# A change to a kernel

A Trainium2 kernel in raw Bass. Each change is traced through the code before it is run; then its result is given, and at the end why.

## The inputs

From the reference program:

~~~python
D_MODEL = 2048
BATCH = 1
SEQ = 256
DEPTH = 2
FFN_HIDDEN = ((8 * D_MODEL + 3 * 256 - 1) // (3 * 256)) * 256
SC_WIDTH = D_MODEL // 2
SC_KERNEL = 3
DN_HEADS = 8
DN_HEAD_DIM = 128
DN_WIDTH = DN_HEADS * DN_HEAD_DIM
DN_CONV = 4
DN_CHUNK = 64
HY_WIDTHS = [SC_WIDTH, SC_WIDTH, SC_WIDTH, 3 * DN_WIDTH, DN_WIDTH, DN_HEADS, DN_HEADS]
HY_COLS = sum(HY_WIDTHS)
NSA_HEADS = 16
NSA_KV_HEADS = 4
NSA_HEAD_DIM = 128
NSA_KV_WIDTH = NSA_KV_HEADS * NSA_HEAD_DIM
CMP_BLOCK = 32
CMP_STRIDE = 16
CMP_HIDDEN = 2 * NSA_HEAD_DIM
SEL_BLOCK = 64
N_SELECT = 16
WINDOW = 512
SEL_Q_BLOCK = 16
WIN_Q_BLOCK = 128
NSA_WIDTHS = [NSA_HEADS * NSA_HEAD_DIM] + [NSA_KV_WIDTH] * 6 + [3 * NSA_HEADS]
NSA_COLS = sum(NSA_WIDTHS)
ATTN_SCALE = NSA_HEAD_DIM ** -0.5
ROPE_THETA = 10000.0
LN_EPS = 1e-5
NORM_EPS = 1e-6
NEG_INF = -1e30
DEEPNORM_ALPHA = (2 * DEPTH) ** 0.25
DEEPNORM_BETA = (8 * DEPTH) ** -0.25
N_EVEN = (DEPTH + 1) // 2
N_ODD = DEPTH // 2
~~~

The reference program's inputs, by name, type and shape:

~~~text
x: float32 [1, 256, 2048]
positions: int32 [1, 256]
ln_mix_g: float32 [2, 2048]
ln_mix_b: float32 [2, 2048]
ln_ffn_g: float32 [2, 2048]
ln_ffn_b: float32 [2, 2048]
ffn_w_in: float32 [2, 2048, 11264]
ffn_w_out: float32 [2, 5632, 2048]
hy_w_in: float32 [1, 2048, 7184]
sc_conv_w: float32 [1, 3, 1024]
dn_conv_w: float32 [1, 4, 3072]
dn_a_log: float32 [1, 8]
dn_dt_bias: float32 [1, 8]
dn_norm_w: float32 [1, 128]
hy_w_out: float32 [1, 2048, 2048]
nsa_w_in: float32 [1, 2048, 5168]
cmp_pos_k: float32 [1, 32, 128]
cmp_w1_k: float32 [1, 4096, 256]
cmp_w2_k: float32 [1, 256, 128]
cmp_pos_v: float32 [1, 32, 128]
cmp_w1_v: float32 [1, 4096, 256]
cmp_w2_v: float32 [1, 256, 128]
nsa_w_out: float32 [1, 2048, 2048]
~~~

## The kernel

This version passes the check below. Parts that the changes do not touch are left out, as marked.

~~~python
from contextlib import ExitStack
import numpy as np
import concourse.bass as bass
from concourse import mybir
F32 = mybir.dt.float32
F32R = mybir.dt.float32r
I32 = mybir.dt.int32
ALU = mybir.AluOpType
ACT = mybir.ActivationFunctionType
AX = mybir.AxisListType
ds = bass.ds
P = 128
D = 2048
KT = D // P
SEQ = 256
NT = SEQ // P
DEPTH = 2
FFN = ((8 * D + 3 * 256 - 1) // (3 * 256)) * 256
FT = FFN // P
CH = 512
# ... lines 21 to 23 left out
NH, NG = 16, 4
HPG = NH // NG
DH = 128
CMPB, STRIDE = 32, 16
NCMP = SEQ // STRIDE - CMPB // STRIDE + 1
NCG = NCMP * NG
CMPH = 2 * DH
# ... lines 31 to 33 left out
SCALE = DH ** -0.5
# ... lines 35 to 41 left out
BLOCKS = (1, 2, 4, 8, 16, 32, 64)
def at(c, i=None, per=0):
    return c if i is None else i * per + c
class Plan:
    def __init__(self):
# ... lines 47 to 55 stand in the diff
            s, c = s + slabs, c + chunks
def trunk(nc, x_in, positions, ln_mix_g, ln_mix_b, ln_ffn_g, ln_ffn_b, ffn_w_in, ffn_w_out,
          hy_w_in, sc_conv_w, dn_conv_w, dn_a_log, dn_dt_bias, dn_norm_w, hy_w_out,
          nsa_w_in, cmp_pos_k, cmp_w1_k, cmp_w2_k, cmp_pos_v, cmp_w1_v, cmp_w2_v, nsa_w_out,
          inv_freq, ln_by_feature, end_positions, out, stop=None):
    plan = Plan()
    S, C = plan.slab, plan.chunk
    ctx = ExitStack()
    with ctx:
# ... lines 65 to 67 left out
        def sb(name, shape, dt=F32, offset=None):
            size = 4 * int(np.prod(shape[1:]))
            if offset is None:
# ... lines 71 to 76 left out
        xt_hi = sb("xt_hi", [P, KT, SEQ], F32R)
        xt_lo = sb("xt_lo", [P, KT, SEQ], F32R)
        x = sb("x", [P, NT, D])
        a_hi = sb("a_hi", [P, 4, SEQ], F32R)
        a_lo = sb("a_lo", [P, 4, SEQ], F32R)
        big_at = place[0]
        big = sb("big", [P, 12288])
        yt = sb("yt", [P, KT, SEQ])
# ... lines 85 to 87 left out
        ones = sb("ones", [P, P])
# ... lines 89 to 99 left out
        sm = sb("sm", [P, 16, 16])
        misc_w = sb("misc_w", [P, 136])
# ... lines 102 to 122 left out
        ba_out = gb_flat[:, 0:SEQ]
# ... lines 124 to 130 left out
        gates_out = ksT[:, 0, 0, :]
# ... lines 132 to 141 left out
        posT = part(2 * CMPB, "p (b l) -> p b l", b=2)
# ... lines 143 to 150 left out
        angle = yt_flat[:, 2048:2240].rearrange("p (a n) -> p a n", a=3)
        turns = yt_flat[:, 2240:2432].rearrange("p (a n) -> p a n", a=3)
# ... lines 153 to 158 left out
        gates = sm[:, 8:14, :].rearrange("p a b -> p (a b)").rearrange("p (t n) -> p t n", t=NT)
        blk_n, blk_w = CMPB * NCG, CMPB * NCG + P - NCG
        blk_at = (gb_at, big_at)
        blk_hi = [sb(f"blk_hi{b}", [P, blk_w], F32R, offset=blk_at[b]) for b in range(2)]
        blk_lo = [sb(f"blk_lo{b}", [P, blk_w], F32R, offset=blk_at[b] + 4 * D) for b in range(2)]
# ... lines 164 to 170 left out
        pair_free = [sem(f"pair_free{n}") for n in range(2)]
        sp_ready = [sem(f"sp_ready{n}") for n in range(4)]
        sp_free = [sem(f"sp_free{n}") for n in range(4)]
        x_in_sem, small_in, nsa_in = sem("x_in_sem"), sem("small_in"), sem("nsa_in")
        gb_in, out_done = sem("gb_in"), sem("out_done")
        consts, pool_chain, x_scaled = sem("consts"), sem("pool_chain"), sem("x_scaled")
        dve, act_done = sem("dve"), sem("act_done")
        var_ready, std_ready, nmr_ready, x_normed = sem("var_ready"), sem("std_ready"), sem("nmr_ready"), sem("x_normed")
        xt_hi_ready, xt_lo_ready = sem("xt_hi_ready"), sem("xt_lo_ready")
# ... lines 180 to 194 left out
        uses([("ba",)])
# ... lines 196 to 214 left out
        uses([("ffn", 0, n) for n in range(2 * FFN // CH)])
        uses([("xT", 2, u) for u in range(8)])
        uses([("gates",), ("kh",), ("kcmp",), ("kcmpT",), ("vh",), ("vcmp",)])
        uses([("kv", b, a) for b in range(2) for a in range(2)])
# ... lines 219 to 225 left out
        uses([("ffn", 1, n) for n in range(2 * FFN // CH)])
        def sp_bank(name):
            return bank[4 + K[name] % 4]
        def wait_sp(eng, name, i=None, per=0):
            eng.wait_ge(sp_ready[K[name] % 4], at(K[name] // 4 + 1, i, per // 4))
# ... lines 231 to 237 stand in the diff
        FP, n_fp = {}, 0
        def hands(names):
            nonlocal n_fp
            for name in names:
# ... lines 242 to 252 left out
        def _(sp):
# ... lines 254 to 261 left out
            def small(name, w):
                lo = w.shape[-1] - P
                slab(S[name], w[:, lo:lo + P].rearrange("(k p) n -> p k n", p=P),
                     lambda v: v.rearrange("p (k n) -> p k n", k=KT))
            def chunk(s, w, col, i=None, per=0):
                for quad in range(4):
                    slab(s + quad, cols(w, quad, col), as_in, i, per)
            def outer(name, w, n):
                with sp.Fori(0, n // 4) as i:
                    for j in range(4):
                        slab(S[name] + j, w[ds(i * 512 + j * P, P), :], lambda v: v, i, 4)
            def ffn(name, layer):
                w = ffn_w_in[layer]
                for j in range(2):
                    chunk(S[name] + 4 * j, w, slice(j * FFN, j * FFN + CH))
                with sp.Fori(0, 5) as i:
                    for n in range(4):
                        chunk(S[name] + 8 + 4 * n, w, ds(i * 2 * CH + (n // 2 + 1) * CH + (n % 2) * FFN, CH), i, 16)
                outer("fout" + name[-1], ffn_w_out[layer], FT)
# ... lines 281 to 289 stand in the diff
            for j in range(2):
                for n, lo in enumerate((SC, 2 * SC, 0)):
                    chunk(S["sc"] + 12 * j + 4 * n, w, slice(lo + j * CH, lo + (j + 1) * CH))
            outer("out0", hy_w_out[0], KT)
# ... lines 294 to 302 stand in the diff
                             lambda v: v.rearrange("p (l n) -> p l n", l=8))
                for n in range(4):
                    chunk(S["kv"] + 4 * n, w, slice(3072 + n * CH, 3072 + (n + 1) * CH))
                for j in range(4):
                    chunk(S["q"] + 4 * j, w, slice(j * CH, (j + 1) * CH))
                outer("out1", nsa_w_out[0], KT)
                ffn("ffn1", 1)
            for n in range(2 * NT):
                sp.wait_ge(out_ready, n + 1)
                rows, col = slice(n // 2 * P, (n // 2 + 1) * P), slice(n % 2 * D // 2, (n % 2 + 1) * D // 2)
# ... lines 313 to 315 left out
        def _(pool):
            def bcast(ap, n):
                return ap.rearrange("(a n) -> a n", a=1).to_broadcast([P, n])
            count = [0]
            def own(ins):
                count[0] += 1
                ins.then_inc(pool_chain, 1)
                pool.wait_ge(pool_chain, count[0])
            def select(ap, pattern, base, mult, fill):
                own(pool.affine_select(out=ap, in_=ap, pattern=pattern, compare_op=ALU.is_ge, fill=fill,
                                       base=base, channel_multiplier=mult))
            own(pool.memset(ident[:, :], 0.0))
            pool.affine_select(out=ident[:, :], in_=ident[:, :], pattern=[[-1, P]], compare_op=ALU.not_equal, fill=1.0,
                               base=0, channel_multiplier=1).then_inc(ident_ready, 1)
            for m, v in ((ones, 1.0), (upper, 1.0), (neg_lower, 0.0), (blk_mask, 0.0)):
                own(pool.memset(m[:, :] if len(m.shape) == 2 else m[:, :, :], v))
            select(upper[:, :], [[1, P]], 0, -1, 0.0)
            select(neg_lower[:, :], [[1, P]], 0, -1, NEG)
            for n, b in enumerate(BLOCKS):
                v = blk_mask[:, n, :].rearrange("p (m a r) -> p m a r", a=2, r=b)[:, :, 1, :]
                own(pool.memset(v, 1.0))
# ... lines 337 to 341 left out
            pool.dma_start(misc_w[:, 0:96], dn_conv_w).then_inc(small_in, 16)
            pool.dma_start(misc_w[:, 96:120], sc_conv_w).then_inc(small_in, 16)
            pool.dma_start(norm_w, bcast(dn_norm_w[0], DH)).then_inc(small_in, 16)
            pool.dma_start(misc_w[:, 120:128], bcast(dn_a_log[0], DNH)).then_inc(small_in, 16)
            pool.dma_start(misc_w[:, 128:136], bcast(dn_dt_bias[0], DNH)).then_inc(small_in, 16)
            def layer_norm(n, g, b):
                pool.wait_ge(gb_free, n + 1)
                if n:
                    pool.wait_ge(x_scaled, NT * n)
                for a, v in enumerate((g, b)):
                    pool.dma_start(gb[:, a, :], bcast(v, D)).then_inc(gb_in, 16)
                pool.dma_start(lnT[:, :, :], ln_by_feature[:, n, :, :]).then_inc(gb_in, 16)
                pool.wait_ge(gb_in, 48 * (n + 1))
                last = 2 * DEPTH - 1 if stop != "l0" else 1
                if n < last:
                    for bk in range(4):
                        wait_sp(pool, ("xT", n + 1, 4 + bk))
                else:
                    return
                for t in range(NT):
# ... lines 362 to 368 stand in the diff
                        own(pool.memset(m[:, t, :], v))
# ... lines 370 to 387 stand in the diff
            return raw[:, h // 2 % RAW_SLOTS, h % 2 * 1024:h % 2 * 1024 + 1024], h % HL_SLOTS
        def outer_src(name):
            return hT if name[0] == "f" else yt
        @block.scalar
        def _(act):
            h_next = [0]
            def halves(count, i=None, per=0):
                for _ in range(count):
                    h = h_next[0]
                    if h >= 2 * total_slabs:
                        return
                    src, slot = half_of(h)
                    if h % 2 == 0:
                        act.wait_ge(slab_in[h // 2 % RAW_SLOTS], at(16 * (h // 2 // RAW_SLOTS + 1), i, 2 * per))
                    if h >= HL_SLOTS:
                        act.wait_ge(half_used, at(h - HL_SLOTS + 1, i, per))
                    act.activation(w_hi[:, slot, :], src, ACT.Copy).then_inc(w_hi_ready, 1)
                    h_next[0] += 1
# ... lines 406 to 409 left out
            def chunk_in(c, i=None, per=0):
                act.wait_ge(half_used, at(chunk_end[c], i, 16 * per))
                return pair(c)
            def split_xt(m):
                for q in range(4):
                    if m == 0:
                        for u in (2 * q, 2 * q + 1):
                            wait_sp(act, ("xT", m, u))
                            ins = act.activation(xt_hi[:, 2 * u:2 * u + 2, :], sp_bank(("xT", m, u))[:, :].rearrange("p (a t) -> p a t", a=2),
                                                 ACT.Copy)
                        ins.then_inc(xt_hi_ready, 1)
                        continue
# ... lines 422 to 427 stand in the diff
                    act.wait_ge(half_used, at(2 * (S[name] + kt) - 6, i, 8))
                    col = kt if i is None else ds(i * 4 + kt, 1)
                    s_ = src[:, col, :]
                    act.activation(a_hi[:, kt % 4, :], s_, ACT.Copy).then_inc(a_hi_ready, 1)
                def quad(kt, i=None):
# ... lines 433 to 439 stand in the diff
            def ln(n, last=False):
                def normalise(t):
# ... lines 442 to 447 stand in the diff
                    act.wait_ge(var_ready, NT * n + t + 1)
                    act.activation(rstd[:, t:t + 1], mv[:, t, 1:2], ACT.Sqrt, bias=eps_ln[:, :]).then_inc(std_ready, 1)
                    if t == 0 and not last:
                        normalise(0)
                if not last:
                    normalise(1)
            def ffn(layer):
                c0, k0 = C[f"ffn{layer}"], K[("ffn", layer, 0)]
                n_sg = layer * (FFN // CH)
                def gate(c, n, i=None):
                    b = chunk_in(c, i, 2)
# ... lines 459 to 462 left out
                    ins.then_inc(pair_free[c % 2], 1)
                def put_hT(k, f, i=None):
                    for a in range(2):
                        act.wait_ge(sp_ready[(k + a) % 4], at((k + a) // 4 + 1, i, 1))
                        col = slice(f + 2 * a, f + 2 * a + 2) if i is None else ds(i * 8 + f + 2 * a, 2)
                        dst = hT[:, col, :]
                        act.activation(dst, bank[4 + (k + a) % 4][:, :].rearrange("p (a t) -> p a t", a=2),
                                       ACT.Copy).then_inc(sp_free[(k + a) % 4], 1)
# ... lines 471 to 481 left out
                for a in range(2):
                    act.wait_ge(sp_free[(k0 + 20 + a) % 4], (k0 + 20 + a) // 4 + 1)
                outer(f"fout{layer}", FT)
            def last_cols(name, n):
# ... lines 486 to 500 stand in the diff
                ins.then_inc(pair_free[c % 2], 1)
            def qkv_turn(i):
                for j in range(2):
                    halves(8, i, 16)
                    c = C["qkv"] + j
                    b = chunk_in(c, i, 1)
                    act.wait_ge(stage_free, at(j + 1, i, 2))
                    for n in range(2):
                        ins = act.activation(conv_in[:, j, 2 * n:2 * n + 2, :],
                                             b[n][:, :].rearrange("p (f t) -> p f t", f=2), ACT.Copy)
                    ins.then_inc(pair_free[c % 2], 1)
            loop_over(3, 16, qkv_turn)
            for j in range(2):
                for n in range(3):
                    halves(8)
                    if n == 0:
                        c = C["sc"] + 3 * j
                        b = chunk_in(c)
                        act.wait_ge(stage_free, 7 + j)
                        for a in range(2):
                            ins = act.activation(conv_in[:, j, 2 * a:2 * a + 2, :],
                                                 b[a][:, :].rearrange("p (f t) -> p f t", f=2), ACT.Copy)
                        ins.then_inc(pair_free[c % 2], 1)
# ... lines 524 to 531 left out
            soft, expA = sm[:, 9, :], misc_w[:, 120:128]
            act.wait_ge(for_act, 1)
            done(act.activation(soft, sm[:, 8, :], ACT.Exp, scale=-1.0))
# ... lines 535 to 538 left out
            done(act.activation(sm[:, 6, :], sm[:, 4, :], ACT.Exp))
            done(act.activation(sm[:, 14, 8:16], sm[:, 14, 8:16], ACT.Exp))
            wait_sp_read(act, ("ba",))
            done(act.activation(sm[:, 2, :].rearrange("p (t h) -> p t h", t=NT), sm[:, 0:2, 0:8], ACT.Sigmoid))
# ... lines 543 to 559 left out
            def put(name, dst, n=512):
                wait_sp(act, name)
                act.activation(dst, sp_bank(name)[:, 0:n].rearrange("p (h d) -> p h d", h=4), ACT.Copy)\
# ... lines 563 to 569 left out
            for t in range(NT):
# ... lines 571 to 579 left out
                for hh in range(2):
                    n_ss += 1
                    act.wait_ge(for_act, n_ss)
                    done(act.activation(sm[:, 11, 4 * hh:4 * hh + 4], sm[:, 10, 4 * hh:4 * hh + 4], ACT.Sqrt,
                                        bias=eps_nm[:, :], scale=1.0 / DH))
# ... lines 585 to 588 left out
            outer("out0", KT)
# ... lines 590 to 592 left out
            ln(1, stop == "l0")
            if stop == "l0":
                return
            def rotary_tables():
                act.wait_ge(for_act, 15)
                for r, n in ((slice(0, P), slice(0, 2)), (slice(0, NCG), slice(2, 3))):
                    m = 2 if n.start == 0 else 1
                    half_n = DH // 2
                    sv = sinb[r] if m == 2 else sinc[r].rearrange("p (t n) -> p t n", t=1)
                    cv = cosb[r] if m == 2 else cosc[r].rearrange("p (t n) -> p t n", t=1)
# ... lines 603 to 623 stand in the diff
                               ACT.Copy).then_inc(sp_free[K[name] % 4], 1)
            for b in range(2):
                if b:
                    halves(3)
                    put_hT(("kh",))
# ... lines 629 to 631 left out
                c = C["w1"] + b
                sums = chunk_in(c)[0][0:NCG, 0:CMPH]
                act.activation(cmp_h[0:NCG], sums, ACT.Gelu_apprx_tanh).then_inc(pair_free[c % 2], 1)
            n_rope = 15
            def rope_stage(c, n):
                b = chunk_in(c)
                act.wait_ge(for_act, n_rope + n)
                for t in range(NT):
                    ins = act.activation(rope_in[:, t, :], b[t][:, :], ACT.Copy)
                ins.then_inc(pair_free[c % 2], 1)
            for n in range(4):
# ... lines 643 to 649 left out
                if n == 1:
                    name = ("vcmp",)
                    wait_sp(act, name)
                    act.activation(vcmp[0:NCMP], sp_bank(name)[0:NCMP, :].rearrange("p (g d) -> p g d", g=NG), ACT.Copy)\
                       .then_inc(sp_free[K[name] % 4], 1)
                c = C["kv"] + n
# ... lines 656 to 658 left out
                b = chunk_in(c)
                for t in range(NT):
                    ins = act.activation(vs[:, n // 2, t, :], b[t][:, :], ACT.Copy)
                ins.then_inc(pair_free[c % 2], 1)
            for j in range(4):
                halves(8)
                rope_stage(C["q"] + j, 2 + j)
            att = n_rope + 6
            for g in range(NG):
                for t in range(NT):
# ... lines 669 to 685 left out
                    act.activation(pT_cmp[0:NCMP], sp_bank(name)[0:NCMP, :], ACT.Copy).then_inc(sp_free[K[name] % 4], 1)
                    for b in range(2):
                        for k in range(t + 1):
                            name = ("pT", g, t, b, k)
                            wait_sp(act, name)
                            act.activation(pT_buf[b][:, k, :], sp_bank(name)[:, :], ACT.Copy).then_inc(sp_free[K[name] % 4], 1)
# ... lines 692 to 700 left out
        def _(dv):
            h_next = [0]
            n_own, n_pe, n_act = [0], [0], [0]
            def own(ins, i=None, per=0):
                n_own[0] += 1
                ins.then_inc(dve, 1)
                dv.wait_ge(dve, at(n_own[0], i, per))
# ... lines 708 to 718 left out
            def halves(count, i=None, per=0):
                for _ in range(count):
                    h = h_next[0]
                    if h >= 2 * total_slabs:
                        return
                    src, slot = half_of(h)
                    dv.wait_ge(w_hi_ready, at(h + 1, i, per))
                    dv.tensor_tensor(w_lo[:, slot, :], src, w_hi[:, slot, :].bitcast(F32), ALU.subtract)\
                      .then_inc(w_lo_ready, 1)
                    h_next[0] += 1
# ... lines 729 to 735 left out
            def chunk_in(c, i=None, per=0):
                dv.wait_ge(half_used, at(chunk_end[c], i, 16 * per))
                return pair(c)
            def chunk_staged(c, i=None, per=0):
                dv.wait_ge(pair_free[c % 2], at(c // 2 + 1, i, per))
# ... lines 741 to 744 left out
            def split_xt(m):
                if m:
                    dv.wait_ge(gb_in, 48 * m)
                for q in range(4):
                    if m == 0:
                        dv.wait_ge(xt_hi_ready, q + 1)
                        for u in (2 * q, 2 * q + 1):
                            v = slice(2 * u, 2 * u + 2)
                            dv.tensor_tensor(xt_lo[:, v, :], sp_bank(("xT", m, u))[:, :].rearrange("p (a t) -> p a t", a=2),
                                             xt_hi[:, v, :].bitcast(F32), ALU.subtract).then_inc(sp_free[K[("xT", m, u)] % 4], 1)
                        mark().then_inc(xt_lo_ready, 1)
                        continue
                    for u in (2 * q, 2 * q + 1):
                        name = ("xT", m, u)
                        wait_sp(dv, name)
                        for a in range(2):
                            kt = 2 * u + a
                            src = sp_bank(name)[:, a * SEQ:(a + 1) * SEQ]
# ... lines 763 to 768 stand in the diff
                      .then_inc(xt_lo_ready, 1)
            def outer(name, n):
                src = outer_src(name)
                def split(kt, i=None):
                    dv.wait_ge(a_hi_ready, at(A0[name] + kt + 1, i, 4))
                    col = kt if i is None else ds(i * 4 + kt, 1)
                    s_ = src[:, col, :]
                    dv.tensor_tensor(a_lo[:, kt % 4, :], s_, a_hi[:, kt % 4, :].bitcast(F32), ALU.subtract)\
                      .then_inc(a_lo_ready, 1)
                def quad(kt, i=None):
# ... lines 779 to 785 stand in the diff
            def ln(n, last=False):
                name = ("out0", "fout0", "out1", "fout1")[n]
                if n:
                    dv.wait_ge(x_scaled, NT * n)
                else:
                    dv.wait_ge(x_in_sem, 16 * NT)
                def add(t):
                    for c in range(4):
                        v = x[:, t, c * CH:(c + 1) * CH]
                        ins = dv.scalar_tensor_tensor(v, v, ALPHA, bank[4 * t + c][:, :], ALU.mult, ALU.add)
                    own(ins)
                def moments(t):
                    for c in range(4):
                        ins = dv.bn_stats(stats[:, t, c, :], x[:, t, c * CH:(c + 1) * CH])
                    own(ins)
                    dv.bn_aggr(mv[:, t, :], stats[:, t, :, :].rearrange("p c s -> p (c s)")).then_inc(var_ready, 1)
                def scale(t):
                    dv.wait_ge(std_ready, NT * n + t + 1)
                    own(dv.reciprocal(rstd[:, t:t + 1], rstd[:, t:t + 1]))
# ... lines 805 to 807 left out
                def result(t):
                    for c in range(2):
                        v, w = x[:, t, c * D // 2:(c + 1) * D // 2], slice(c * D // 2, (c + 1) * D // 2)
                        own(dv.scalar_tensor_tensor(v, v, mv[:, t, 0:1], gb[:, 0, w], ALU.subtract, ALU.mult))
# ... lines 812 to 815 left out
                dv.wait_ge(half_used, 2 * (S[name] + (FT if n % 2 else KT)))
# ... lines 817 to 825 left out
            def ffn(layer):
                c0, k0 = C[f"ffn{layer}"], K[("ffn", layer, 0)]
                n_hid = layer * (FFN // CH)
                def up(c, k, first, i=None):
# ... lines 830 to 834 left out
                    for t in range(NT):
                        ins = dv.tensor_tensor(hid[:, t, :], b[t][:, :], sg[:, t, :], ALU.mult)
                        ins.then_inc(hid_ready if t else pair_free[c % 2], 1)
# ... lines 838 to 845 left out
            dv.memset(sm[:, 15, :], 0.0).then_inc(stage_free, 2)
# ... lines 847 to 872 left out
            for j in range(2):
# ... lines 874 to 881 left out
                ins.then_inc(pair_free[(c + 1) % 2], 1)
                dv.wait_ge(pair_free[(c + 1) % 2], (c + 1) // 2 + 1)
# ... lines 884 to 890 left out
                ins.then_inc(pair_free[(c + 2) % 2], 1)
# ... lines 892 to 894 left out
            wait_sp_read(dv, ("ba",))
# ... lines 896 to 932 left out
            for t in range(NT):
# ... lines 934 to 978 left out
                for hh in range(2):
# ... lines 980 to 991 left out
                    sp_out(dv.tensor_tensor(AT, sp4(("qs", hh)), over(egc[:, heads[hh]], DH), ALU.mult), ("qs", hh))
# ... lines 993 to 995 left out
                for hh in range(2):
# ... lines 997 to 1006 left out
                    own(dv.tensor_tensor(E, AT, AT, ALU.mult))
                    to_act(dv.tensor_reduce(sm[:, 10, 4 * hh:4 * hh + 4], E, AX.X, ALU.add))
                for hh in range(2):
# ... lines 1010 to 1012 left out
                    r = sm[:, 11, 4 * hh:4 * hh + 4]
                    own(dv.reciprocal(r, r))
# ... lines 1015 to 1020 left out
            outer("out0", KT)
            ln(0)
            split_xt(1)
            mark().then_inc(gb_free, 1)
            ffn(0)
            ln(1, stop == "l0")
# ... lines 1027 to 1039 stand in the diff
                for part_ in (TWO_PI_1, TWO_PI_2, TWO_PI_3):
                    own(dv.scalar_tensor_tensor(av, tv, -part_, av, ALU.mult, ALU.add))
                own(dv.tensor_scalar(av, av, PI, -PI, ALU.min, ALU.max))
                ins = dv.scalar_tensor_tensor(tv, av, -1.0, av, ALU.mult, ALU.max)
# ... lines 1044 to 1055 stand in the diff
                        src = kcT[:, b, g, 16 * hf:16 * hf + 16 * NCMP].rearrange("p (n l) -> p l n", l=16)
                        ins = dv.tensor_tensor(blk_sum[:, lo, g * NCMP:(g + 1) * NCMP], src, over(posT[:, b, lo], NCMP), ALU.add)
                own(ins)
            def block_hi(b):
                own(dv.tensor_copy(blk_hi[b][:, 0:blk_n], yt_flat[:, 0:blk_n]))
            def block_lo(b):
                dv.tensor_tensor(blk_lo[b][:, 0:blk_n], yt_flat[:, 0:blk_n], blk_hi[b][:, 0:blk_n].bitcast(F32), ALU.subtract)\
                  .then_inc(for_pe, 1)
            dv.wait_ge(x_scaled, 2 * NT)
# ... lines 1065 to 1071 stand in the diff
            for cv, sv in ((cosb, sinb), (cosc[0:NCG].unsqueeze(1), sinc[0:NCG].unsqueeze(1))):
                own(dv.tensor_copy(cv[:, :, 0:hd], cv[:, :, hd:]))
                own(dv.tensor_scalar(sv[:, :, 0:hd], sv[:, :, hd:], -1.0, None, ALU.mult))
            block_sum(1)
            halves(2)
# ... lines 1077 to 1084 left out
            rows_ = slice(0, NCG)
            ra, rb = rope_a[rows_, 0, 0:DH], rope_b[rows_, 0, 0:DH]
            dv.tensor_tensor(ra, kb[rows_, 0:DH], cosc[rows_], ALU.mult)
            dv.tensor_tensor(rb[:, 0:hd], kb[rows_, hd:DH], sinc[rows_, 0:hd], ALU.mult)
            sp_out(dv.tensor_tensor(rb[:, hd:DH], kb[rows_, 0:hd], sinc[rows_, hd:DH], ALU.mult), name)
            wait_sp_read(dv, name)
            dv.tensor_tensor(ra, ra, rb, ALU.add).then_inc(for_pe, 1)
            def rope(c):
                chunk_staged(c)
                for t in range(NT):
# ... lines 1095 to 1098 left out
                    dv.tensor_tensor(vb[:, :, 0:hd], v[:, :, hd:DH], bc(sinb[:, t, 0:hd], 4), ALU.mult)
                    ins = dv.tensor_tensor(vb[:, :, hd:DH], v[:, :, 0:hd], bc(sinb[:, t, hd:DH], 4), ALU.mult)
# ... lines 1101 to 1121 left out
            wait_sp_read(dv, ("gates",))
# ... lines 1123 to 1176 left out
        def _(pe):
# ... lines 1178 to 1193 left out
            def xT(m):
# ... lines 1195 to 1197 left out
                for u in range(8):
# ... lines 1199 to 1202 left out
                    for a in range(2):
                        for t in range(NT):
                            ins = pe.transpose(b[:, a * SEQ + t * P:a * SEQ + (t + 1) * P],
                                               x[:, t, (2 * u + a) * P:(2 * u + a + 1) * P], ident[:, :])
                    sp_done(ins, name)
            def slab_in_chunk(s, quad, b, by_token, i, per, m=None):
                if m is not None:
                    pe.wait_ge(xt_lo_ready, 4 * m + quad + 1)
                for hf in range(2):
                    h = 2 * (s + quad) + hf
                    pe.wait_ge(w_lo_ready, at(h + 1, i, 2 * per))
                    for kk in range(2):
                        kt = 4 * quad + 2 * hf + kk
                        cols = slice(kk * CH, (kk + 1) * CH)
                        hi, lo = w_hi[:, h % HL_SLOTS, cols], w_lo[:, h % HL_SLOTS, cols]
                        if by_token:
                            for t in range(NT):
                                v = slice(t * P, (t + 1) * P)
                                ins = passes(b[t][:, :], xt_hi[:, kt, v], xt_lo[:, kt, v], hi, lo, kt == 0, kt == KT - 1)
                        else:
                            for f in range(4):
                                v = slice(f * P, (f + 1) * P)
                                ins = passes(b[f // 2][:, f % 2 * SEQ:(f % 2 + 1) * SEQ], hi[:, v], lo[:, v],
                                             xt_hi[:, kt, :], xt_lo[:, kt, :], kt == 0 and f % 2 == 0, kt == KT - 1, True)
# ... lines 1227 to 1229 left out
            def chunk(s, c, by_token, i=None, per=0, between=None, m=None):
                if c >= 2:
                    pe.wait_ge(pair_free[c % 2], at(c // 2, i, per // 2))
                b = pair(c)
                for quad in range(4):
                    ins = slab_in_chunk(s, quad, b, by_token, i, 4 * per, m)
# ... lines 1236 to 1242 stand in the diff
                for hf in range(2):
                    h = 2 * s + hf
# ... lines 1245 to 1252 stand in the diff
                    used(ins)
            def small_T(name, c, src):
                pe.wait_ge(pair_free[c % 2], c // 2 + 1)
                b = sp_use((name,))
                for t in range(NT):
                    ins = pe.transpose(b[:, t * P:(t + 1) * P], src[:, t * P:(t + 1) * P], ident[:, :])
                sp_done(ins, (name,))
            def outer(name, n, layer):
# ... lines 1261 to 1263 left out
                c = chunks_before[name]
                for p in range(2):
                    pe.wait_ge(pair_free[p], (c - p + 1) // 2)
                def tile(kt, tokens, i=None):
                    pe.wait_ge(a_lo_ready, at(A0[name] + kt + 1, i, 4))
                    for hf in range(2):
                        h = 2 * (S[name] + kt) + hf
                        pe.wait_ge(w_lo_ready, at(h + 1, i, 8))
                        for cc in range(2):
                            cols = slice(cc * CH, (cc + 1) * CH)
                            for t in tokens:
                                v = slice(t * P, (t + 1) * P)
                                ins = passes(bank[4 * t + 2 * hf + cc][:, :], a_hi[:, kt % 4, v], a_lo[:, kt % 4, v],
                                             w_hi[:, h % HL_SLOTS, cols], w_lo[:, h % HL_SLOTS, cols],
                                             i is None and kt == 0, i is None and kt == n - 1)
# ... lines 1279 to 1281 left out
                for kt in range(4):
                    tile(kt, range(NT))
                with pe.Fori(0, n // 4 - 2) as i:
                    for kt in range(4, 8):
                        tile(kt, range(NT), i)
                for kt in range(n - 4, n - 2):
                    tile(kt, range(NT))
                for t in range(NT):
                    for kt in range(n - 2, n):
                        ins = tile(kt, range(t, t + 1))
                        if t == 0 and kt == n - 1:
                            ins.then_inc(first_whole, 1)
            def ffn(layer):
                s0, c0 = S[f"ffn{layer}"], C[f"ffn{layer}"]
                n_hid = layer * (FFN // CH)
                def hidden_T(pair_no, n_h, i=None):
                    pe.wait_ge(hid_ready, at(n_h, i, 2))
                    for a in range(2):
                        name = ("ffn", layer, 2 * pair_no + a)
                        b = sp_use(name, i, 4)
                        for f in range(2):
                            for t in range(NT):
                                ins = pe.transpose(b[:, f * SEQ + t * P:f * SEQ + (t + 1) * P],
                                                   hid[:, t, (2 * a + f) * P:(2 * a + f + 1) * P], ident[:, :])
                        sp_done(ins, name)
                for n in range(2):
                    chunk(s0 + 4 * n, c0 + n, True, m=None if n else 2 * layer + 1)
                with pe.Fori(0, 5) as i:
                    for n in range(2):
                        chunk(s0 + 8 + 8 * n, c0 + 2 + 2 * n, True, i, 4, lambda: hidden_T(n, n_hid + n + 1, i))
                        chunk(s0 + 12 + 8 * n, c0 + 3 + 2 * n, True, i, 4)
                hidden_T(10, n_hid + 11)
# ... lines 1314 to 1325 stand in the diff
            for n in range(6):
                chunk(S["sc"] + 4 * n, C["sc"] + n, False)
            handed(("g",))
            b = sp_use(("gc",))
            pe.matmul(b[:, 0:16], upper[:, :], sm[:, 3, :], start=True, stop=True)
            sp_done(pe.matmul(b[:, 16:24], ones[:, :], sm[:, 3, 0:8], start=True, stop=True), ("gc",))
            for u in range(8):
# ... lines 1333 to 1335 left out
                sp_done(pe.matmul(b[:, :], ones[:, :], dn_tile(u % 2).rearrange("p h d -> p (h d)"), start=True, stop=True), name)
            handed(("kn",))
            def transposes(name, srcs, rows=P):
                b = sp_use(name)
                for h, src in enumerate(srcs):
# ... lines 1341 to 1354 left out
            for t in range(NT):
                v = slice(t * P, (t + 1) * P)
                tiles = [[dn_tile(6 * hh + n) for n in range(6)] for hh in range(2)]
                for hh in range(2):
                    _, _, _, T, _, G = tiles[hh]
                    handed(("rows", t, hh))
                    for name, m in (("row", G), ("beta", T)):
                        b = sp_use((name, t, hh))
                        sp_done(pe.matmul(b[:, :], ones[:, :], flat(m), start=True, stop=True), (name, t, hh))
# ... lines 1364 to 1396 left out
                    transposes(("y", t, hh), [tiles[hh][1][:, h, :] for h in range(4)])
            outer("out0", KT, 0)
            xT(1)
            ffn(0)
# ... lines 1401 to 1410 stand in the diff
                b = sp_use(name)
                for k in range(2):
                    ins = pe.transpose(b[:, 64 * k:64 * k + NCG], cmp_h[0:NCG, k * P:(k + 1) * P], ident[0:NCG, 0:NCG])
                sp_done(ins, name)
            def keys_cmp():
# ... lines 1416 to 1418 left out
                for k in range(2):
                    ins = pe.matmul(b[0:NCG, 0:DH], cmp_hT[:, k, 0:NCG], w2[:, 0, k, :], start=k == 0, stop=k == 1)
                sp_done(ins, name)
            def keys_cmp_T():
# ... lines 1423 to 1427 left out
                sp_done(pe.transpose(b[:, 0:NCG], rope_a[0:NCG, 0, 0:DH], ident[0:NCG, 0:NCG]), name)
            def values_cmp():
# ... lines 1430 to 1432 left out
                for g in range(NG):
                    for k in range(2):
                        ins = pe.matmul(b[0:NCMP, g * DH:(g + 1) * DH], cmp_hT[:, k, g * NCMP:(g + 1) * NCMP],
                                        w2[:, 1, k, :], start=k == 0, stop=k == 1)
                sp_done(ins, name)
            for b_ in range(2):
                c = C["w1"] + b_
                pe.wait_ge(pair_free[c % 2], c // 2)
# ... lines 1441 to 1443 left out
                for q in range(8):
                    h = 2 * (S["w1"] + 4 * b_) + q
                    pe.wait_ge(w_lo_ready, h + 1)
                    for ll in range(4):
                        l = 4 * q + ll
                        cols, v = slice(ll * CMPH, (ll + 1) * CMPH), slice(l * NCG, l * NCG + P)
                        ins = passes(b[:, 0:CMPH], blk_hi[b_][:, v], blk_lo[b_][:, v], w_hi[:, h % HL_SLOTS, cols],
# ... lines 1451 to 1479 left out
            for j in range(4):
                chunk(S["q"] + 4 * j, C["q"] + j, True,
                      between=(lambda: turned([("q", 2 * j - 2 + a) for a in range(2)])) if j else None)
# ... lines 1483 to 1565 left out
~~~

## The check

Each version is built for the chip and then run in the instruction-level simulator with its race detector on. The run must end, and the outputs must be finite and agree with the reference within bounds. A version can fail by a data race, a semaphore race, a deadlock, NaN or inf, wrong values, a read of memory that it has not written, or a refusal by the build. The simulator fills memory that was never written with NaN and refuses most reads of bytes that still belong to an earlier tile. The race detector takes semaphore waits and drains, with what follows from them, as order. Queue order serves between TensorE's matmuls and transposes, except in the row-tile case below; on another engine it does not order a compute instruction's write after an earlier compute instruction's read, whatever the distance. It also counts as data races, when nothing orders them, two engines on one PSUM bank and 32-partition quadrant, reads included; two matmuls from different row tiles of one tiling mode into one bank and quadrant; and two Pool instructions in which different Q7 cores both read or both write the same 16 partitions, the cores being counted from each operand's start partition. A wait on an engine's compute instruction covers its earlier compute instructions. Most reads of SBUF or PSUM bytes last written under another tensor's name are refused, padding included.

## Change 1, to the kernel above

~~~diff
--- before.py
+++ after.py
@@ -47,9 +47,9 @@
         self.slab, self.chunk = {}, {}
         s = c = 0
         for name, slabs, chunks in (
-            ("ba", 1, 1), ("z", 8, 2), ("qkv", 24, 6), ("sc", 24, 6), ("out0", 16, 0),
+            ("z0", 4, 1), ("ba", 1, 1), ("z1", 4, 1), ("qkv", 24, 6), ("sc", 24, 6), ("out0", 16, 0),
             ("ffn0", 88, 22), ("fout0", FT, 0),
-            ("gates", 1, 1), ("kcvc", 8, 2), ("w1", 8, 2), ("kv", 16, 4), ("q", 16, 4), ("out1", 16, 0),
+            ("kc", 4, 1), ("gates", 1, 1), ("vc", 4, 1), ("w1", 8, 2), ("kv", 16, 4), ("q", 16, 4), ("out1", 16, 0),
             ("ffn1", 88, 22), ("fout1", FT, 0),
         ):
             self.slab[name], self.chunk[name] = s, c
@@ -231,7 +231,7 @@
         def wait_sp_read(eng, name):
             eng.wait_ge(sp_free[K[name] % 4], K[name] // 4 + 1)
         chunk_end = {}
-        for name, m in (("ba", 0), ("z", 2), ("qkv", 6), ("sc", 6), ("ffn0", 22), ("gates", 0), ("kcvc", 2), ("w1", 2),
+        for name, m in (("ba", 0), ("z0", 1), ("z1", 1), ("qkv", 6), ("sc", 6), ("ffn0", 22), ("gates", 0), ("kc", 1), ("vc", 1), ("w1", 2),
                         ("kv", 4), ("q", 4), ("ffn1", 22)):
             for n in range(m or 1):
                 chunk_end[C[name] + n] = 2 * S[name] + (8 * (n + 1) if m else 2)
@@ -281,9 +281,10 @@
             for t in range(NT):
                 sp.dma_start(x[:, t, :], x_in[0, t * P:(t + 1) * P, :]).then_inc(x_in_sem, 16)
             w = hy_w_in[0]
-            small("ba", w)
             for j in range(2):
-                chunk(S["z"] + 4 * j, w, slice(6144 + j * CH, 6144 + (j + 1) * CH))
+                chunk(S[f"z{j}"], w, slice(6144 + j * CH, 6144 + (j + 1) * CH))
+                if j == 0:
+                    small("ba", w)
             with sp.Fori(0, 3) as i:
                 for j in range(2):
                     chunk(S["qkv"] + 4 * j, w, ds(i * 2 * CH + 3 * SC + j * CH, CH), i, 8)
@@ -294,9 +295,10 @@
             ffn("ffn0", 0)
             if stop != "l0":
                 w = nsa_w_in[0]
-                small("gates", w)
-                for b in range(2):
-                    chunk(S["kcvc"] + 4 * b, w, slice(2048 + b * CH, 2048 + (b + 1) * CH))
+                for b, name in enumerate(("kc", "vc")):
+                    chunk(S[name], w, slice(2048 + b * CH, 2048 + (b + 1) * CH))
+                    if b == 0:
+                        small("gates", w)
                 for b, w1 in enumerate((cmp_w1_k, cmp_w1_v)):
                     for q in range(4):
                         slab(S["w1"] + 4 * b + q, w1[0][q * 1024:(q + 1) * 1024, :].rearrange("(l p) n -> p l n", p=P),
@@ -362,7 +364,6 @@
                     own(pool.tensor_tensor(x[:, t, :], x[:, t, :], gb[:, 0, :], ALU.mult))
                     pool.tensor_tensor(x[:, t, :], x[:, t, :], gb[:, 1, :], ALU.add).then_inc(x_scaled, 1)
             layer_norm(0, ln_mix_g[0], ln_mix_b[0])
-            layer_norm(1, ln_ffn_g[0], ln_ffn_b[0])
             if stop != "l0":
                 for t in range(NT):
                     for m, v, fill in ((neg_cmp, 0.0, NEG), (ok_cmp, 1.0, 0.0)):
@@ -370,18 +371,19 @@
                         select(m[:, t, :], [[-STRIDE, NCMP]], t * P - (CMPB - 1), 1, fill)
                 own(pool.memset(neg_upper, 0.0))
                 select(neg_upper[:, 1, :], [[-1, P]], 0, 1, NEG)
-                pool.wait_ge(xt_lo_ready, 12)
                 for t in range(NT):
-                    pool.dma_start(angle[:, t, 0:1].bitcast(I32), positions[0][t * P:(t + 1) * P].rearrange("(p a) -> p a", a=1)).then_inc(nsa_in, 16)
-                pool.dma_start(angle[0:NCG, 2, 0:1].bitcast(I32), end_positions).then_inc(nsa_in, 16)
-                for a in range(3):
-                    pool.dma_start(turns[:, a, :], bcast(inv_freq, DH // 2)).then_inc(nsa_in, 16)
-                for b, (w, p) in enumerate(((cmp_w2_k, cmp_pos_k), (cmp_w2_v, cmp_pos_v))):
+                    pool.dma_start(misc_w[:, 64 + t:65 + t].bitcast(I32), positions[0][t * P:(t + 1) * P].rearrange("(p a) -> p a", a=1)).then_inc(nsa_in, 16)
+                pool.dma_start(misc_w[0:NCG, 66:67].bitcast(I32), end_positions).then_inc(nsa_in, 16)
+                pool.dma_start(misc_w[:, 0:64], bcast(inv_freq, DH // 2)).then_inc(nsa_in, 16)
+                for b, p in enumerate((cmp_pos_k, cmp_pos_v)):
+                    pool.dma_start(posT[:, b, :], p).then_inc(nsa_in, 16)
+            layer_norm(1, ln_ffn_g[0], ln_ffn_b[0])
+            if stop != "l0":
+                for b, w in enumerate((cmp_w2_k, cmp_w2_v)):
                     pool.dma_start(w2[:, b, :, :], w[0].rearrange("(k p) n -> p k n", p=P)).then_inc(nsa_in, 16)
-                    pool.dma_start(posT[:, b, :], p).then_inc(nsa_in, 16)
                 layer_norm(2, ln_mix_g[1], ln_mix_b[1])
                 layer_norm(3, ln_ffn_g[1], ln_ffn_b[1])
-        total_slabs = S["gates"] if stop == "l0" else S["fout1"] + FT
+        total_slabs = S["kc"] if stop == "l0" else S["fout1"] + FT
         LEAD = 3
         A0 = {"out0": 0, "fout0": KT, "out1": KT + FT, "fout1": 2 * KT + FT}
         def half_of(h):
@@ -422,6 +424,8 @@
                     for u in (2 * q, 2 * q + 1):
                         wait_sp_read(act, ("xT", m, u))
                     act.activation(xt_hi[:, 4 * q:4 * q + 4, :], yt[:, 4 * q:4 * q + 4, :], ACT.Copy).then_inc(xt_hi_ready, 1)
+                    if q < LEAD - 1:
+                        halves(1)
             def outer(name, n):
                 src = outer_src(name)
                 def split(kt, i=None):
@@ -433,7 +437,7 @@
                     for j in range(4):
                         if kt + j + 1 < n:
                             split(kt + j + 1, i)
-                        halves(2, i, 8)
+                        halves(2 if kt + j < n - 2 or i is not None else n - 1 - kt - j, i, 8)
                 split(0)
                 loop_over(n // 4 - 1, 8, lambda i: quad(0, i))
                 quad(n - 4)
@@ -442,6 +446,8 @@
                     act.wait_ge(nmr_ready, NT * n + t + 1)
                     m = 4 if t else 1
                     for c in range(m):
+                        if c == 2:
+                            halves(1)
                         v = x[:, t, c * D // m:(c + 1) * D // m]
                         act.activation(v, v, ACT.Identity, bias=nmr[:, t:t + 1], scale=rstd[:, t:t + 1]).then_inc(x_normed, 1)
                 for t in range(NT):
@@ -486,15 +492,16 @@
                 return sp_bank(name)[:, 0:SEQ].rearrange("p (t m) -> p t m", t=NT)[:, :, P - n:]
             halves(LEAD)
             split_xt(0)
-            halves(2)
-            b = chunk_in(C["ba"])
-            act.activation(ba_out, b[0][:, 0:SEQ], ACT.Copy).then_inc(pair_free[0], 1)
             for j in range(2):
+                if j:
+                    halves(2)
+                    c = C["ba"]
+                    act.activation(ba_out, chunk_in(c)[0][:, 0:SEQ], ACT.Copy).then_inc(pair_free[c % 2], 1)
                 halves(8)
-                if j == 0:
+                if j:
                     wait_sp(act, ("ba",))
                     act.activation(sm[:, 0:NT, :], last_cols(("ba",), 2 * DNH), ACT.Copy).then_inc(sp_free[K[("ba",)] % 4], 1)
-                c = C["z"] + j
+                c = C[f"z{j}"]
                 b = chunk_in(c)
                 for t in range(NT):
                     ins = act.activation(z_tok[:, t, 4 * j:4 * j + 4, :], b[t][:, :].rearrange("p (h d) -> p h d", h=4), ACT.Silu)
@@ -603,21 +610,22 @@
                     act.activation(sv[:, :, half_n:], angle[r, n, :], ACT.Sin)
                     done(act.activation(cv[:, :, half_n:], turns[r, n, :], ACT.Sin, bias=half_pi[r], scale=-1.0))
             split_xt(2)
-            halves(2)
-            c = C["gates"]
-            b = chunk_in(c)
-            act.activation(gates_out, b[0][:, 0:SEQ], ACT.Copy).then_inc(pair_free[c % 2], 1)
-            for n in range(2):
+            for n, kv in enumerate(("kc", "vc")):
+                if n:
+                    halves(2)
+                    c = C["gates"]
+                    act.activation(gates_out, chunk_in(c)[0][:, 0:SEQ], ACT.Copy).then_inc(pair_free[c % 2], 1)
                 halves(8)
-                if n == 0:
+                if n:
                     wait_sp(act, ("gates",))
                     act.activation(gates, last_cols(("gates",), 3 * NH), ACT.Sigmoid).then_inc(sp_free[K[("gates",)] % 4], 1)
-                    rotary_tables()
-                c = C["kcvc"] + n
+                c = C[kv]
                 b = chunk_in(c)
                 for a in range(2):
                     ins = act.activation(kcT[:, n, 2 * a:2 * a + 2, :], b[a][:, :].rearrange("p (f t) -> p f t", f=2), ACT.Copy)
                 ins.then_inc(pair_free[c % 2], 1)
+                if n == 0:
+                    rotary_tables()
             def put_hT(name):
                 wait_sp(act, name)
                 act.activation(cmp_hT[:, :, 0:NCG], sp_bank(name)[:, 0:128].rearrange("p (k n) -> p k n", k=2)[:, :, 0:NCG],
@@ -763,6 +771,8 @@
                             ins = dv.tensor_scalar(yt[:, kt, :], src, lnT[:, 0, kt:kt + 1], lnT[:, 1, kt:kt + 1],
                                                    ALU.mult, ALU.add)
                         ins.then_inc(sp_free[K[name] % 4], 1)
+                    if q < LEAD:
+                        halves(1)
                     dv.wait_ge(xt_hi_ready, 4 * m + q + 1)
                     v = slice(4 * q, 4 * q + 4)
                     dv.tensor_tensor(xt_lo[:, v, :], yt[:, v, :], xt_hi[:, v, :].bitcast(F32), ALU.subtract)\
@@ -779,7 +789,7 @@
                     for j in range(4):
                         if kt + j + 1 < n:
                             split(kt + j + 1, i)
-                        halves(2, i, 8)
+                        halves(2 if kt + j < n - 2 or i is not None else n - 1 - kt - j, i, 8)
                 split(0)
                 loop_over(n // 4 - 1, 8, lambda i: quad(0, i))
                 quad(n - 4)
@@ -1027,13 +1037,13 @@
             if stop == "l0":
                 return
             split_xt(2)
-            halves(2)
-            dv.wait_ge(nsa_in, 16 * 10)
+            halves(3)
+            dv.wait_ge(nsa_in, 16 * 8)
             rows = [(slice(0, P), slice(0, 2)), (slice(0, NCG), slice(2, 3))]
             for r, n in rows:
                 for a in range(n.start, n.stop):
-                    own(dv.tensor_copy(sm[r, 15, a:a + 1], angle[r, a, 0:1].bitcast(I32)))
-                    own(dv.tensor_scalar(angle[r, a, :], turns[r, a, :], sm[r, 15, a:a + 1], None, ALU.mult))
+                    own(dv.tensor_copy(sm[r, 15, a:a + 1], misc_w[r, 64 + a:65 + a].bitcast(I32)))
+                    own(dv.tensor_scalar(angle[r, a, :], misc_w[r, 0:64], sm[r, 15, a:a + 1], None, ALU.mult))
                 av, tv = angle[r, n, :], turns[r, n, :]
                 own(dv.tensor_scalar(tv, av, float(1 / (2 * np.pi)), ROUND, ALU.mult, ALU.add))
                 own(dv.tensor_scalar(tv, tv, ROUND, None, ALU.subtract))
@@ -1044,12 +1054,12 @@
                 if n.start == 0:
                     own(ins)
             to_act(ins)
-            halves(8)
+            halves(5)
             for b in range(2):
                 for v in (blk_hi[b], blk_lo[b]):
                     dv.tensor_scalar(v[:, blk_n:blk_w], ones[:, 0:blk_w - blk_n], 0.0, None, ALU.mult)
             def block_sum(b):
-                chunk_staged(C["kcvc"] + b)
+                chunk_staged(C["vc" if b else "kc"])
                 for hf in range(2):
                     lo = slice(16 * hf, 16 * hf + 16)
                     for g in range(NG):
@@ -1065,7 +1075,7 @@
             block_sum(0)
             block_hi(0)
             block_lo(0)
-            halves(8)
+            halves(2 + 8)
             dv.wait_ge(from_act, 16)
             n_from[0] = 16
             hd = DH // 2
@@ -1236,7 +1246,7 @@
                     if quad == 0 and between:
                         between()
                 used(ins)
-            def small(s, c, m):
+            def small(s, c):
                 if c >= 2:
                     pe.wait_ge(pair_free[c % 2], c // 2)
                 b = pair(c)[0]
@@ -1245,8 +1255,6 @@
                     pe.wait_ge(w_lo_ready, h + 1)
                     for kk in range(KT // 2):
                         kt = hf * (KT // 2) + kk
-                        if kt % 4 == 0:
-                            pe.wait_ge(xt_lo_ready, 4 * m + kt // 4 + 1)
                         cols = slice(kk * P, (kk + 1) * P)
                         ins = passes(b[:, 0:SEQ], w_hi[:, h % HL_SLOTS, cols], w_lo[:, h % HL_SLOTS, cols],
                                      xt_hi[:, kt, :], xt_lo[:, kt, :], kt == 0, kt == KT - 1)
@@ -1314,12 +1322,11 @@
                 outer(f"fout{layer}", FT, layer)
             order = {"out0": ("y", 1, 1), "fout0": ("ffn", 0, 21), "out1": ("oT", NG - 1, NT - 1), "fout1": ("ffn", 1, 21)}
             ks_before = {n: range(K[last] + 1) for n, last in order.items()}
-            chunks_before = {"out0": C["ffn0"], "fout0": C["gates"], "out1": C["ffn1"], "fout1": C["fout1"]}
+            chunks_before = {"out0": C["ffn0"], "fout0": C["kc"], "out1": C["ffn1"], "fout1": C["fout1"]}
             xT(0)
-            small(S["ba"], C["ba"], 0)
-            for j in range(2):
-                chunk(S["z"] + 4 * j, C["z"] + j, True,
-                      between=None if j else lambda: small_T("ba", C["ba"], ba_out))
+            chunk(S["z0"], C["z0"], True, m=0)
+            small(S["ba"], C["ba"])
+            chunk(S["z1"], C["z1"], True, between=lambda: small_T("ba", C["ba"], ba_out))
             with pe.Fori(0, 3) as i:
                 for j in range(2):
                     chunk(S["qkv"] + 4 * j, C["qkv"] + j, False, i, 2)
@@ -1401,10 +1408,9 @@
             if stop == "l0":
                 return
             xT(2)
-            small(S["gates"], C["gates"], 2)
-            for n in range(2):
-                chunk(S["kcvc"] + 4 * n, C["kcvc"] + n, False,
-                      between=None if n else lambda: small_T("gates", C["gates"], gates_out))
+            chunk(S["kc"], C["kc"], False, m=2)
+            small(S["gates"], C["gates"])
+            chunk(S["vc"], C["vc"], False, between=lambda: small_T("gates", C["gates"], gates_out))
             n_fpe = n_fp
             def hidden_T(name, c):
                 pe.wait_ge(pair_free[c % 2], c // 2 + 1)
~~~

### Trace

**Step 1. Hunks in order.**
- Plan and `chunk_end`: `ba` moves between `z0` and `z1`; `gates` between `kc` and `vc`.
- SP: the slab order follows.
- Pool: mask fills, positions, `inv_freq` and `posT` loads move ahead of `layer_norm(1)`. Positions and `inv_freq` now go to `misc_w[:, 0:67]`. `pool.wait_ge(xt_lo_ready, 12)` goes; the `w2` loads follow `layer_norm(1)`; `nsa_in` drops from ten DMAs to eight.
- `total_slabs` uses `S["kc"]`.
- ACT: `split_xt` and `normalise` gain halves, `outer` loses some; the z/ba and kc/gates/vc sections are reordered; `rotary_tables` runs after the kc copy.
- DVE: `split_xt` gains halves, `outer` loses some; `nsa_in` 128; angles come from `misc_w`; halves become 3, 5, 2+8.
- PE: `small` loses its `xt_lo_ready` wait; chunk order changes; `chunks_before` uses `C["kc"]`.

**Step 2. Slab and chunk numbers.** z0 has slabs 0-3 and c=0; ba slab 4, c=1; z1 slabs 5-8, c=2; qkv starts at slab 9, c=3, as before. Ends: z0 8, ba 8+2=10, z1 10+8=18. In layer 1, c=37 is kc, 38 gates, 39 vc, and w1 stays at 40. PE walks z0, ba, z1 in that same order, so half indices agree with SP.

**Step 3. Pair semaphores at the start.** Does PE meet the right counts? z0 and ba have c<2 and wait for nothing. z1 waits `pair_free[0]` ≥ 1, given by the z0 Silu. `small_T` waits `pair_free[1]` ≥ 0+1, given by the `ba_out` copy. qkv c=3 waits `pair_free[1]` ≥ 1, met by that copy. The counts close.

ACT has issued 3+8=11 halves before z0's end at 8, 13 before ba's end at 10, and 21 before z1's end at 18: lead 3 throughout. ACT reads the `("ba",)` bank after the halves of z1, while `small_T` sits after quad 0 of z1 and needs only the earlier copy. No cycle. DVE's early halves lie in lines left out; the total of 18 is unchanged.

**Step 4. `small` without `xt_lo_ready`.** Who orders `xt_lo`? `chunk(S["z0"], ..., m=0)` waits `4 * m + quad + 1` for quads 0 to 3 on the same PE queue before `small` starts; `kc` does so with m=2. Closed.

**Step 5. Halves around `outer`.** The last quad gives 2, 2, then n-1-(n-2)=1, then 0, so 2n-3 in all. ACT recovers one in `normalise(1)` at `c == 2` and two in `split_xt` for q=0,1. DVE recovers three for q=0,1,2. Both make 3.

Can they block each other? With H the next half, DVE q=0 waits for half H, issued by ACT before `split_xt`. At q=1 it waits for H+1, issued after ACT's q=0 copy, which needs only DVE's yt writes that precede its halves. At q=2 the same holds for H+2. `half_used` is complete because DVE's `ln` waits `2 * (S[name] + ...)` first. The final outer ends exactly at the last half. No deadlock.

**Step 6. kc, gates, vc on DVE and ACT.** Lead 0-2; DVE `halves(3)` gives 3-5, then tables and `to_act`, then `halves(5)` gives 6-10, covering kc's 8. ACT's `halves(8)` gives 3-10, then the kc copy, then `rotary_tables` waiting on `for_act`, already sent. DVE's remaining 10 match ACT's 2+8. `chunk_staged(kc)` needs `pair_free[1]` ≥ 19 from ACT's copy. This closes.

**Step 7. New tenant of `misc_w`.** Columns 0:96 held `dn_conv_w`. Pool loads after `layer_norm(0)`, which waits for `("xT", 1, 4 + bk)`; those transposes follow DVE's `ln(0)` results and so DVE's conv work. `expA` at 120:128 is not overlapped. On the read side, DVE waits `nsa_in` 16*8: 2+1+1+2+2 = 8 DMAs, the full count. Row 2 reads only 0:60, which `end_positions` wrote. Other `nsa_in` waits, if any, are not printed.

`angle` overlays yt tiles 8-9, which DVE's `xt_lo` subtraction reads. The `own(dv.tensor_copy(sm...))` before the first angle write waits on a later DVE instruction, so it covers those reads.

**Step 8. Locations of `posT`, masks, `w2`.** `part` and the mask definitions are left out, so aliasing during ffn0 cannot be judged.

**Step 9. What the moved Pool block also ordered.** DVE's pad writes are `dv.tensor_scalar(v[:, blk_n:blk_w], ...)` over `blk_hi[b]` and `blk_lo[b]`. Here blk_n = 32*60 = 1920 and blk_w = 1988. For b=0, `blk_lo` starts at `gb_at + 4 * D`, that is at `gb[:, 1, 0]`, so the pad covers `gb[:, 1, 1920:1988]`.

Who last reads those bytes? `layer_norm(1)` on Pool, t=1: `pool.tensor_tensor(x[:, t, :], x[:, t, :], gb[:, 1, :], ALU.add).then_inc(x_scaled, 1)`. `dv.wait_ge(x_scaled, 2 * NT)` stands only after the pad loop.

Before the change, `nsa_in` closed this. After `layer_norm(1)` Pool ran `own(pool.memset(...))` and the selects, each waiting on `pool_chain`, which covers the earlier add; only then came the DMAs whose total DVE waited for.

Now those owns precede `layer_norm(1)`. After its last add come directly `pool.dma_start(w2[...]).then_inc(nsa_in, 16)`, with no wait. DMA completion therefore says the add was issued, not that it finished. The Trainium skill's GPSIMD page says Pool completion gates only what waits on that instruction's semaphore.

**Step 10. Does another wait order it?** DVE's earlier waits are `gb_in` 96 (before Pool's reads), `sp_ready` of xT(2) (from x before scaling), `xt_hi_ready`, `w_hi_ready`, and `nsa_in`. ACT's halves depend on `slab_in` and `half_used`, and PE's kc chunk on xt and weights; in the printed lines none follows from `x_scaled` 4. The intervening lines of DVE's sequence are printed in the kernel or the diff. The pad write and Pool's final read of `gb` are unordered.

**Step 11. Weighing.** The reordering of chunks and halves holds, and the `nsa_in` count agrees. The expected failure is a data race in SBUF on `gb[:, 1, 1920:1988]`, DVE pad write against Pool's last add of `layer_norm(1)`. It would be met before any wrong value could show. Remaining doubt: whether the detector lets a Pool-issued DMA stand for the completion of Pool's earlier compute. The hidden aliasing of `posT` and the masks could only add another race.

Verdict before the run: it fails with a data race (chance of passing: 27 in 100).

### Result

The version failed with a data race.

~~~text
RaceCondition: Single-core race (core 0)
WRITE(blk_lo0_77) without proper synchronization with prior op READ(gb_59) which is Pool instruction #72, but this WRITE is only synchronized with Pool instructions through #71.
Prior Instruction I-981 :  PL TensorTensor wait:S[pool_chain]>=42 out=[dt.float32@x_54_set+2048:[[4096, 128], [1, 2048]]] in=[dt.float32@x_54_set+2048:[[4096, 128], [1, 2048]], dt.float32@gb_59_set+2048:[[4096, 128], [1, 2048]]] op=AluOpType.add  update:S[x_scaled]++1
Current Instruction I-4755 : DVE TensorScalarPtr out=[dt.float32r@blk_lo0_77_set+1920:[[1988, 128], [1, 68]]] in=[dt.float32@ones_61_set:[[128, 128], [1, 68]], 0] op0=AluOpType.mult reverse0=False op1=AluOpType.bypass reverse1=False apply_transpose=False is_tensor_scalar_addr=False is_scalar_tensor_tensor=False is_tensor_tensor_scan=False negate_second_output=False 
~~~

## Trying a fix

Step 9 found this fault. The READ of gb_59 at +2048 is Pool's last add in layer_norm(1), instruction #72; the WRITE at blk_lo0_77+1920, 68 columns, is DVE's pad. The existing wait on x_scaled must precede the pad loop.

~~~diff
--- before.py
+++ after.py
@@ -1056,4 +1056,5 @@
             to_act(ins)
             halves(5)
+            dv.wait_ge(x_scaled, 2 * NT)
             for b in range(2):
                 for v in (blk_hi[b], blk_lo[b]):
@@ -1072,5 +1073,4 @@
                 dv.tensor_tensor(blk_lo[b][:, 0:blk_n], yt_flat[:, 0:blk_n], blk_hi[b][:, 0:blk_n].bitcast(F32), ALU.subtract)\
                   .then_inc(for_pe, 1)
-            dv.wait_ge(x_scaled, 2 * NT)
             block_sum(0)
             block_hi(0)
~~~

The add itself raises x_scaled to 4, so the moved wait covers #72 before any pad. It adds no cycle: DVE's nsa_in wait of 128 already needs the w2 loads, which Pool issues after that add, and every semaphore total stays the same. The remaining risk is a second race hidden behind this one, through the left-out places of kcT, posT, w2 and the masks; that weighs less than the direct cure. Chance of passing: 82 in 100.

The patched version passed the check.

The run confirms that waiting on `x_scaled` before the fills removes the reported race and leaves no other failure in this check; the patched version was not run on a chip. The patch cures the fault and keeps the whole change. It gives up only a possible overlap of the fills with Pool's last add. "must precede the pad loop" is too strong: a Pool wait on `x_scaled` before the `w2` loads would also do.

## Why change 1 failed

The deciding rule, from the Trainium skill's GPSIMD page, is that a Pool instruction's completion gates what waits on its semaphore and does not hold back the next Pool instruction. By the check's rule, a wait on a later Pool compute instruction covers it too. Before the change, the `pool_chain` waits of the mask fills stood between the add and every `nsa_in` DMA.

Whether on a chip the fill could zero part of the bias row before Pool reads it is not run.

The trace in hindsight. The forecast was right, and steps 9 and 10 decided it. A slip: step 7 says that `angle` overlays yt tiles 8-9. `angle` is `yt_flat[:, 2048:2240]`, which lies in tile 8 alone; it is `turns`, at 2240:2432, that reaches into tile 9. The conclusion stands. The result settles the doubt in step 11 about a Pool DMA standing for earlier Pool compute: it does not. Steps 3 and 7 lean partly on left-out DVE lines and step 8 leaves aliasing open; the patched version, which keeps those placements, met no fault there.

To carry over. When Pool compute moves ahead of another Pool block, look for semaphore waits elsewhere that covered that block only through the moved instructions; a Pool DMA issued after an add, with no wait that covers the add and no drain between them, does not show the race detector that the add has finished reading.
